# Transformer stack with several attention mixers, gated FFNs and split-precision matmuls

A Trainium2 kernel in raw Bass, and a series of changes to it. Each change is traced through the code, then its result is given.

The kernel walks one list of stages on every engine, each engine running its own part of a stage. Weight panels are loaded from the sync queue into raw buffers, and the scalar and vector engines split each panel into a high and a low part for the tensor engine, which accumulates in the eight PSUM banks of `ps`. Intermediate tiles share the SBUF buffers `arena` and `proj`, while `const` holds the identity, masks and rotary tables. In `mix_ab`, sixteen attention units pass through `SC`: eight add a relative-position bias from `BIAS`, eight add the top-k mask `MSK`. Semaphores with running counts order every hand-over between engines.

## The inputs

The reference program's inputs, by name, type and shape:

~~~text
x: float32 [1, 256, 1024]
n1_g: float32 [1, 1024]
ffn1_w_in: float32 [1, 1024, 5632]
ffn1_w_out: float32 [1, 2816, 1024]
n2_g: float32 [1, 1024]
w_in: float32 [1, 1024, 4936]
rel_bias: float32 [1, 8, 257]
w_branch_a: float32 [1, 512, 1024]
w_branch_b: float32 [1, 512, 1024]
w_out: float32 [1, 1024, 1024]
n3_g: float32 [1, 1024]
ffn2_w_in: float32 [1, 1024, 5632]
ffn2_w_out: float32 [1, 2816, 1024]
nf_g: float32 [1024]
norm_gains_2: float32 [4, 4, 1024]
sb_w_qkv_2: float32 [2, 1024, 3072]
sb_w_o_2: float32 [2, 1024, 1024]
conv_w_in_2: float32 [1, 1024, 3072]
conv_w_2: float32 [1, 3, 1024]
conv_w_out_2: float32 [1, 1024, 1024]
gla_w_in_2: float32 [1, 1024, 3088]
gla_w_gate_up_2: float32 [1, 16, 512]
gla_b_gate_2: float32 [1, 512]
gla_head_norm_2: float32 [1, 4, 256]
gla_w_o_2: float32 [1, 1024, 1024]
ffn_w_up_2: float32 [4, 1024, 4096]
ffn_w_down_2: float32 [4, 4096, 1024]
~~~

## The kernel

This version passes the check below. Parts that the changes do not touch are left out, as marked.

~~~python
from contextlib import ExitStack
import numpy as np
import concourse.bass as bass
from concourse import mybir
F32 = mybir.dt.float32
F32R = mybir.dt.float32r
ALU = mybir.AluOpType
ACT = mybir.ActivationFunctionType
AX_X = mybir.AxisListType.X
P = 128
SEQ = 256
NT = SEQ // P
D = 1024
KT = D // P
BANK = 512
PANELS = 4
PART = PANELS * BANK
EPS = 1e-6
FAR = -1.0e30
TAKEN = -3.0e38
FF1 = 2816
FF1_STEP = 256
FF1_ITERS = FF1 // FF1_STEP
FF2 = 4096
FF2_STEP = 512
FF2_ITERS = FF2 // FF2_STEP
DEPTH2 = 4
C_QB, C_QI, C_KB, C_KI, C_VB, C_WI = 0, 512, 1024, 1152, 1280, 1408
C_QA, C_KA, C_VA, C_GA, C_GB = 1536, 2048, 2560, 3072, 4096
PCOLS = 5120
ROPE_HEADS = 20
TOPK = 64
SPAN = 384
K_ID, K_ONES, K_GT, K_LT, K_LE, K_COS, K_SIN, KCOLS = 0, 128, 256, 384, 512, 576, 608, 640
ARENA = 6656
QK_BANKS = {"mix_ab": 9, "mix_sb": 8, "mix_conv": 8, "mix_gla": 4}
def stage_list():
    st = []
    cnt = {}
    def add(kind, **kw):
        kw["kind"] = kind
        st.append(kw)
        return kw
    def norm(to="y"):
        add("norm", to=to)
    norm(); add("trans"); add("gated"); add("add", scale=0.5)
    norm(); add("trans"); add("lin", doubles=5); add("mix_ab"); add("branch")
    add("trans"); add("out"); add("add", scale=1.0)
    norm(); add("trans"); add("gated"); add("add", scale=0.5)
    norm(to="x")
    for layer in range(DEPTH2):
        norm(); add("trans")
        kind = layer % 3
        add("lin", doubles=3)
# ... lines 55 to 117 left out
def constants():
    c = np.zeros((P, KCOLS), np.float32)
    p = np.arange(P)[:, None]
    f = np.arange(P)[None, :]
    c[:, K_ID:K_ID + P] = p == f
    c[:, K_ONES:K_ONES + P] = 1.0
    c[:, K_GT:K_GT + P] = p > f
    c[:, K_LT:K_LT + P] = p < f
    c[:, K_LE:K_LE + 64] = (p % 64) <= f[:, :64]
    inv = np.power(np.float32(500000.0), -np.arange(0, 16, 2, dtype=np.float32) / np.float32(16)).astype(np.float32)
    ang = (np.arange(SEQ, dtype=np.float32)[:, None] * inv[None, :]).astype(np.float32)
    cos = np.cos(ang).astype(np.float32).reshape(NT, P, 8)
    sin = np.sin(ang).astype(np.float32).reshape(NT, P, 8)
    for t in range(NT):
        c[:, K_COS + 16 * t:K_COS + 16 * t + 16] = np.concatenate([cos[t], cos[t]], 1)
        c[:, K_SIN + 16 * t:K_SIN + 16 * t + 16] = np.concatenate([-sin[t], sin[t]], 1)
    return c
def build(nc, x_in, w_parts, gains, const_in, bias_line, conv_w, gla_low, gla_up, gla_b, out):
    STAGES, TOTAL = stage_list()
    with ExitStack() as ctx:
        def sb(name, shape, dt=F32):
            return ctx.enter_context(nc.sbuf_tensor(name, shape, dt))
        def sem(name):
            return ctx.enter_context(nc.semaphore(name))
# ... lines 142 to 161 left out
        ps = ctx.enter_context(nc.psum_tensor("ps", [P, 8, BANK], F32))
        ident = const[:, K_ID:K_ID + P]
        Y = arena[:, 0:2048].rearrange("p (t d) -> p t d", t=NT)
        R = arena[:, 2048:3072].rearrange("p (t f) -> p t f", t=NT)
        H = arena[:, 3072:4096].rearrange("p (t f) -> p t f", t=NT)
        EG = arena[:, 4096:4608].rearrange("p (t f) -> p t f", t=NT)
        BIAS = arena[:, 4608:6656].rearrange("p (h k) -> p h k", h=8)
        ROPE_A = arena[:, 3584:3904].rearrange("p (h e) -> p h e", e=16)
        ROPE_B = arena[:, 3904:4224].rearrange("p (h e) -> p h e", e=16)
        REL = [proj[:, 0, 0:384], proj[:, 0, 384:768]]
        IXS = proj[:, 0, 768:1152]
        MSK = proj[:, 1, 0:384]
        SC = [proj[:, 0, 1536:1920], proj[:, 0, 1920:2304]]
        PTB = [proj[:, 1, 1536:1920], proj[:, 1, 1920:2304]]
        spare = [arena[:, 4096 + SPAN * i:4096 + SPAN * (i + 1)] for i in range(6)]
        spare += [proj[:, t, 3072 + SPAN * i:3072 + SPAN * (i + 1)] for t in range(NT) for i in range(5)]
        SA, SN, SL, SW = spare[0:4], spare[4:8], spare[8:12], spare[12:16]
        BT = arena[:, 0:2048].rearrange("p (k n) -> p k n", k=KT)
        HT = arena[:, 2048:4112].rearrange("p (k n) -> p k n", k=KT)
        AC = arena[:, 4112:6160].rearrange("p (k n) -> p k n", k=KT)
        GQK = arena[:, 0:2048]
        GC = arena[:, 2048:3072]
        GL = arena[:, 3072:4096]
        GQX = arena[:, 4096:5120]
        GQI = arena[:, 5120:6144]
        LOW = arena[:, 6144:6400]
        EL = arena[:, 6400:6416]
        GKN, GST = GQK[:, 0:1024], GL
        GK = [proj[:, 0, 3072:3328], proj[:, 0, 3328:3840], proj[:, 0, 3840:4608], proj[:, 1, 3072:4096]]
        GKS = proj[:, 1, 4096:5120]
        GS = proj[:, 0, 4608:5120]
        def acc_tile(t):
            return ps[:, 2 * t:2 * t + 2, :].rearrange("p b n -> p (b n)")
# ... lines 195 to 283 left out
        GAINS = TOTAL["gain"]
        class Slots:
            def __init__(self):
                self.n = [0, 0, 0, 0]
            def take(self, s):
                self.n[s] += 1
                return self.n[s] - 1
        class Steps:
            def __init__(self, eng, s):
                self.eng, self.s, self.n = eng, s, 0
            def __call__(self, ins):
                self.n += 1
                ins.then_inc(self.s, 1)
                self.eng.wait_ge(self.s, self.n)
        block = ctx.enter_context(nc.Block())
        @block.sync
        def _(sp):
            slots = Slots()
            gains_sent = [0]
            state = {"part": 0}
            def load_part(s, part, n):
                if not isinstance(n, int) or n >= 1:
                    sp.wait_ge(lo_ready[s], n)
                sp.dma_start(raw[s][:], w_parts[bass.ds(part, 1), :, :].rearrange("a p n -> (a p) n")
                             ).then_inc(raw_in[s], 16)
            def load_parts(slot_ids):
                for s in slot_ids:
                    load_part(s, state["part"], slots.take(s))
                    state["part"] += 1
            def loop_parts(slot_ids, first, last):
                base, part0 = list(slots.n), state["part"]
                with sp.Fori(first, last) as i:
                    for j, s in enumerate(slot_ids):
                        load_part(s, (i - first) * len(slot_ids) + (part0 + j), (i - first) + base[s])
                for s in slot_ids:
                    slots.n[s] += last - first
                state["part"] += (last - first) * len(slot_ids)
            def load_gains(upto):
                while gains_sent[0] < min(upto, GAINS):
                    q = gains_sent[0]
                    if q >= 2:
                        sp.wait_ge(gain_used, q - 1)
                    sp.dma_start(gain[:, q % 2, :], gains[q:q + 1, :].to_broadcast([P, D])
                                 ).then_inc(gain_in[q % 2], 16)
                    gains_sent[0] += 1
            load_gains(2)
            for s in STAGES:
                kind = s["kind"]
                if kind == "gated":
                    load_parts([0, 1, 2])
                    load_parts([0, 1, 2])
                    load_gains(s["n_gain"] + 2)
                    loop_parts([0, 1, 2], 2, FF1_ITERS)
                elif kind == "squared":
                    load_parts([0, 1, 2, 3])
                    load_parts([0, 1, 2, 3])
                    load_gains(s["n_gain"] + 2)
                    loop_parts([0, 1, 2, 3], 2, FF2_ITERS)
                elif kind == "lin":
                    load_parts([0, 1, 2, 3])
                    load_gains(s["n_gain"] + 2)
                    loop_parts([0, 1, 2, 3], 1, s["doubles"])
                elif kind in ("out", "branch"):
                    load_parts([0, 1, 2, 3])
                    load_gains(s["n_gain"] + 2)
                elif kind == "store":
                    sp.wait_ge(x_ready, NT * s["n_x"])
                    for t in range(NT):
                        sp.dma_start(out[t * P:(t + 1) * P, :], x[:, t, :]).then_inc(out_done, 16)
                    sp.wait_ge(out_done, 16 * NT)
        @block.scalar
        def _(act):
            slots = Slots()
            step = Steps(act, act_step)
            early = {"done": -1}
            act.dma_start(x[:], x_in.rearrange("(t p) d -> p t d", p=P)).then_inc(x_in_sem, 16)
            act.dma_start(const[:], const_in).then_inc(const_sem, 16)
            for dst, src in ((cw[:], conv_w), (wlow[:], gla_low), (wup[:], gla_up), (bgate[:], gla_b)):
                act.dma_start(dst, src).then_inc(small_sem, 16)
            def split_hi(s, n):
                act.wait_ge(raw_in[s], (n + 1) * 16)
                if not isinstance(n, int) or n >= 1:
                    act.wait_ge(w_used[s], n)
                nc.scalar.activation(whi[s][:], raw[s][:], ACT.Copy).then_inc(hi_ready[s], 1)
            def split_next(ids):
                for s in ids:
                    split_hi(s, slots.take(s))
            def split_early(index):
                for j in range(index + 1, len(STAGES)):
                    if STAGES[j]["kind"] in ("gated", "squared", "lin", "out", "branch"):
                        split_next([0, 1])
                        STAGES[j].setdefault("early", set()).add("act")
                        return
            def row_stat_log(s):
# ... lines 378 to 383 left out
            def ffn(index, s, iters, gated):
# ... lines 385 to 387 left out
                def hidden_hi(i):
                    act.wait_ge(ht_ready, i + (up0 + 1))
                    nc.scalar.activation(hhi[:, :, 0:kt, :], ps[:, 6:8, 0:kt * P].rearrange("p t (k n) -> p t k n", k=kt),
                                         ACT.Copy).then_inc(hhi_ready, 1)
                def activate(i):
                    act.wait_ge(up_ready, i + (up0 + 1))
                    if gated:
                        if not isinstance(i, int) or i >= 1:
                            act.wait_ge(h_ready, i + up0)
                        nc.scalar.activation(EG[:], ps[:, 4:6, 0:FF1_STEP], ACT.Exp, scale=-1.0).then_inc(gexp_ready, 1)
                    else:
                        if not isinstance(i, int) or i >= 1:
                            act.wait_ge(h_ready, i + up0)
                        nc.scalar.activation(R[:], ps[:, 4:6, :], ACT.Relu).then_inc(relu_ready, 1)
                def body(i, n):
# ... lines 403 to 407 left out
                    activate(i)
                if "act" not in s.get("early", ()):
                    split_next([0, 1])
                activate(0)
# ... lines 412 to 420 left out
            def lin(index, s):
                base = s["n_lin"]
                def evac(j, col):
                    act.wait_ge(lin_ready, j + (base + 1))
                    b = 4 + 2 * col
                    nc.scalar.activation(proj[:, :, bass.ds(j * BANK, BANK)], ps[:, b:b + 2, :], ACT.Copy).then_inc(lin_evac, 1)
                if "act" not in s.get("early", ()):
                    split_next([0, 1])
                n0 = list(slots.n)
# ... lines 430 to 443 left out
            def trans_hi(s):
                for b in range(4):
                    t, half = b // 2, b % 2
                    act.wait_ge(tr_ready, 4 * s["n_tr"] + b + 1)
                    nc.scalar.activation(xhi[:, 4 * half:4 * half + 4, t * P:(t + 1) * P],
                                         ps[:, b, :].rearrange("p (k n) -> p k n", k=4), ACT.Copy).then_inc(xhi_ready, 1)
            def copy_t(base, b, scale=1.0, dst=None):
                act.wait_ge(qk_tr, base + b + 1)
                d = dst if dst is not None else arena[:, b * BANK:(b + 1) * BANK]
                return nc.scalar.activation(d, ps[:, b % 4, :], ACT.Copy, scale=scale).then_inc(qk_act, 1)
            def mix_ab(s):
                act.wait_ge(lin_evac, s["n_lin"])
                g = proj[:, :, C_GA:C_GA + 2 * D]
                nc.scalar.activation(g, g, ACT.Exp, scale=-1.0).then_inc(sig_exp, 1)
                for b in range(0, 9, 2):
                    copy_t(0, b)
                for h in range(8):
                    act.wait_ge(ix_ready, h + 1)
                    if h >= 2:
                        act.wait_ge(ix_acc, h - 1)
                    nc.scalar.activation(REL[h % 2], ps[:, 4 + h % 4, 0:SPAN], ACT.Relu, scale=0.125).then_inc(ix_relu, 1)
                def exps(u):
                    act.wait_ge(nmax_ready, u + 1)
                    for t, (a, b) in enumerate(((256, 384), (0, 256))):
                        ins = nc.scalar.activation(SC[u % 2][:, a:b], SC[u % 2][:, a:b], ACT.Exp,
                                                   bias=unit_stat[:, 1, u % 2, t:t + 1],
                                                   accum_out=unit_stat[:, 2, u % 2, t:t + 1])
                    ins.then_inc(p_exp, 1)
                def pt_copy(u):
                    act.wait_ge(ptr_ready, u + 1)
                    if u >= 2:
                        act.wait_ge(pv_ready, u - 1)
                    nc.scalar.activation(PTB[u % 2], ps[:, 6 + u % 2, 0:SPAN], ACT.Copy).then_inc(pt_ready, 1)
                def o_hi(b):
                    act.wait_ge(pv_ready, 4 * b + 4)
                    nc.scalar.activation(xhi[:, 2 * b:2 * b + 2, :], ps[:, b, :].rearrange("p (k n) -> p k n", k=2),
                                         ACT.Copy).then_inc(xhi_ready, 1)
                for u in range(18):
                    if u < 16:
                        exps(u)
                    if 1 <= u < 17:
                        pt_copy(u - 1)
                    if u >= 2 and (u - 2) % 4 == 3:
                        o_hi((u - 2) // 4)
# ... lines 488 to 508 left out
            def sb_o_hi(u0, b):
                act.wait_ge(sbpv_ready, u0 + 4 * b + 4)
                nc.scalar.activation(xhi[:, 2 * b:2 * b + 2, :], ps[:, b, :].rearrange("p (k n) -> p k n", k=2),
                                     ACT.Copy).then_inc(xhi_ready, 1)
# ... lines 513 to 567 left out
            for index, s in enumerate(STAGES):
# ... lines 569 to 595 left out
                elif kind == "branch":
                    if "act" not in s.get("early", ()):
                        split_next([0, 1])
                    split_next([2, 3])
# ... lines 600 to 609 left out
        def _(dve):
            slots = Slots()
            step = Steps(dve, dve_step)
            def split_lo(s, n):
                dve.wait_ge(hi_ready[s], n + 1)
                nc.vector.tensor_tensor(wlo[s][:], raw[s][:], whi[s][:].bitcast(F32), ALU.subtract).then_inc(lo_ready[s], 1)
            def split_next(ids):
                for s in ids:
                    split_lo(s, slots.take(s))
            def split_early(index):
                for j in range(index + 1, len(STAGES)):
                    if STAGES[j]["kind"] in ("gated", "squared", "lin", "out", "branch"):
                        split_next([0, 1])
                        STAGES[j].setdefault("early", set()).add("dve")
                        return
            def row_stat(s, width, cols=NT):
# ... lines 626 to 635 left out
            def ffn(index, s, iters, gated):
# ... lines 637 to 639 left out
                def hidden_lo(i):
                    dve.wait_ge(hhi_ready, i + (up0 + 1))
                    nc.vector.tensor_tensor(hlo[:, :, 0:kt, :], ps[:, 6:8, 0:kt * P].rearrange("p t (k n) -> p t k n", k=kt),
                                            hhi[:, :, 0:kt, :].bitcast(F32), ALU.subtract).then_inc(hlo_ready, 1)
                def gate(i):
                    if not gated:
                        return
                    dve.wait_ge(gden_ready, i + (gt0 + 1))
                    nc.vector.reciprocal(EG[:], EG[:]).then_inc(grec_ready, 1)
                    dve.wait_ge(grec_ready, i + (gt0 + 1))
                    nc.vector.tensor_tensor(R[:, :, 0:FF1_STEP], ps[:, 4:6, 0:FF1_STEP], EG[:], ALU.mult).then_inc(gact_ready, 1)
                    dve.wait_ge(gact_ready, i + (gt0 + 1))
                    nc.vector.tensor_tensor(H[:, :, 0:FF1_STEP], ps[:, 4:6, FF1_STEP:2 * FF1_STEP], R[:, :, 0:FF1_STEP],
                                            ALU.mult).then_inc(h_ready, 1)
                def body(i, n):
# ... lines 655 to 659 left out
                    gate(i)
                if "dve" not in s.get("early", ()):
                    split_next([0, 1])
                gate(0)
# ... lines 664 to 672 left out
            def lin(index, s):
                if "dve" not in s.get("early", ()):
                    split_next([0, 1])
                n0 = list(slots.n)
# ... lines 677 to 681 left out
                split_next([2, 3])
                split_early(index)
            def x_lo(s, b, src):
                dve.wait_ge(xhi_ready, 4 * s["n_xt"] + b + 1)
                return src
            def copy_t(base, b, scale=1.0, dst=None):
                dve.wait_ge(qk_tr, base + b + 1)
                d = dst if dst is not None else arena[:, b * BANK:(b + 1) * BANK]
                if scale == 1.0:
                    nc.vector.tensor_copy(d, ps[:, b % 4, :]).then_inc(qk_dve, 1)
                else:
                    nc.vector.tensor_scalar(d, ps[:, b % 4, :], scale, None, ALU.mult).then_inc(qk_dve, 1)
            def mixed_lo(s, b):
                dve.wait_ge(xhi_ready, 4 * s["n_xt"] + b + 1)
                nc.vector.tensor_tensor(xlo[:, 2 * b:2 * b + 2, :], ps[:, b, :].rearrange("p (k n) -> p k n", k=2),
                                        xhi[:, 2 * b:2 * b + 2, :].bitcast(F32), ALU.subtract).then_inc(xlo_ready, 1)
            def mix_ab(s):
                dve.wait_ge(bias_sem, 16)
                step(nc.vector.memset(BIAS[0:64, :, 0:64], FAR))
                dve.wait_ge(lin_evac, s["n_lin"] - 10 + 3)
                step(nc.vector.tensor_scalar(wsc[:], proj[:, :, C_WI:C_WI + 8], 8.0 ** -0.5, None, ALU.mult))
                for b in range(1, 9, 2):
                    copy_t(0, b)
                for h in range(8):
                    dve.wait_ge(ix_relu, h + 1)
                    for t, (a, b) in enumerate(((256, 384), (0, 256))):
                        if h == 0:
                            ins = nc.vector.tensor_scalar(IXS[:, a:b], REL[0][:, a:b], wsc[:, t, 0:1], None, ALU.mult)
                        else:
                            ins = nc.vector.scalar_tensor_tensor(out=IXS[:, a:b], in0=REL[h % 2][:, a:b],
                                                                 scalar=wsc[:, t, h:h + 1], in1=IXS[:, a:b],
                                                                 op0=ALU.mult, op1=ALU.add)
                        if t == 0:
                            ins.then_inc(dve_step, 1)
                            step.n += 1
                    ins.then_inc(ix_acc, 1)
                    dve.wait_ge(dve_step, step.n)
                    dve.wait_ge(ix_acc, h + 1)
                step(nc.vector.memset(IXS[0:64, 192:256], FAR))
                step(nc.vector.memset(IXS[0:64, 320:384], FAR))
                for r in range(TOPK // 8):
                    for t, (a, b) in enumerate(((256, 384), (0, 256))):
                        ins = nc.vector.max(top8[:, t, :], IXS[:, a:b])
                        ins.then_inc(dve_step, 1)
                        step.n += 1
                    for t, (a, b) in enumerate(((256, 384), (0, 256))):
                        dve.wait_ge(dve_step, step.n - 1 + t if t == 0 else step.n - 1)
                        nc.vector.match_replace(IXS[:, a:b], top8[:, t, :], IXS[:, a:b], TAKEN).then_inc(dve_step, 1)
                        step.n += 1
                    dve.wait_ge(dve_step, step.n)
                step(nc.vector.tensor_scalar(MSK, IXS, TAKEN, 1.0, ALU.is_equal, ALU.subtract))
                step(nc.vector.tensor_scalar(MSK, MSK, -FAR, None, ALU.mult))
                dve.wait_ge(sig_den, 1)
                g = proj[:, :, C_GA:C_GA + 2 * D]
                step(nc.vector.reciprocal(g, g))
                def unit(u):
                    dve.wait_ge(score_ready, u + 1)
                    if u >= 2:
                        dve.wait_ge(ptr_ready, u - 1)
                    bank = ps[:, 4 + u % 2, :]
                    if u < 8:
                        step(nc.vector.scalar_tensor_tensor(out=SC[u % 2][:, 0:256], in0=bank[:, 0:256], scalar=0.125,
                                                            in1=BIAS[:, u, 255::-1], op0=ALU.mult, op1=ALU.add))
                        nc.vector.scalar_tensor_tensor(out=SC[u % 2][:, 256:384], in0=bank[:, 256:384], scalar=0.125,
                                                       in1=BIAS[:, u, 127::-1], op0=ALU.mult, op1=ALU.add
                                                       ).then_inc(biased, 1)
                    else:
                        nc.vector.scalar_tensor_tensor(out=SC[u % 2], in0=bank[:, 0:SPAN], scalar=0.125, in1=MSK,
                                                       op0=ALU.mult, op1=ALU.add).then_inc(biased, 1)
                    dve.wait_ge(biased, u + 1)
                    nc.vector.reduce_max(unit_stat[:, 0, u % 2, 0:1], SC[u % 2][:, 256:384], AX_X)
                    step(nc.vector.reduce_max(unit_stat[:, 0, u % 2, 1:2], SC[u % 2][:, 0:256], AX_X))
                    nc.vector.tensor_scalar(unit_stat[:, 1, u % 2, :], unit_stat[:, 0, u % 2, :], -1.0, None, ALU.mult
                                            ).then_inc(nmax_ready, 1)
                for u in range(18):
                    if u < 16:
                        unit(u)
                    if 1 <= u < 17:
                        dve.wait_ge(p_exp, u)
                        nc.vector.reciprocal(unit_stat[:, 3, (u - 1) % 2, :], unit_stat[:, 2, (u - 1) % 2, :]
                                             ).then_inc(rden_ready, 1)
                    if u >= 2 and (u - 2) % 4 == 3:
                        mixed_lo(s, (u - 2) // 4)
# ... lines 765 to 774 left out
            def mix_sb(s):
# ... lines 776 to 779 left out
                for u in range(18):
# ... lines 781 to 797 left out
                    if v >= 3 and (v - 3) % 4 == 3 and u < 18:
                        mixed_lo(s, (v - 3) // 4 - 0) if (v - 3) // 4 < 3 else None
                mixed_lo(s, 3)
            def mix_conv(s):
# ... lines 802 to 824 left out
            def mix_gla(s):
# ... lines 826 to 828 left out
                for j in range(4):
                    dve.wait_ge(gate_ps, j // 2 + 1)
                    ins = nc.vector.tensor_scalar(GC[:, j * 256:(j + 1) * 256], ps[:, 5 + j // 2, (j % 2) * 256:(j % 2 + 1) * 256],
                                                  bgate[:, j:j + 1], None, ALU.add)
                    if j < 3:
                        step(ins)
# ... lines 835 to 840 left out
                step(nc.vector.tensor_tensor_scan(GL, GQX, GC, 0.0, ALU.mult, ALU.add))
                nc.vector.tensor_scalar(GC, GL, 1.0 / 16.0, None, ALU.mult).then_inc(cum_ready, 1)
                dve.wait_ge(cum_ready, 1)
                c16 = GC.rearrange("p (b n) -> p b n", n=16)
                c64 = GC.rearrange("p (c n) -> p c n", n=64)
                nc.vector.tensor_tensor(GQX.rearrange("p (b n) -> p b n", n=16), c16, c16[:, :, 7:8].to_broadcast([P, 64, 16]),
                                        ALU.subtract).then_inc(gdiff_ready, 1)
                for a in range(4):
                    w = 16 * (a + 1)
                    nc.vector.tensor_tensor(GK[a].rearrange("p (c n) -> p c n", n=w),
                                            c64[:, :, 16 * a + 7:16 * a + 8].to_broadcast([P, 16, w]), c64[:, :, 0:w],
                                            ALU.subtract).then_inc(gdiff_ready, 1)
                nc.vector.tensor_tensor(GKS.rearrange("p (c n) -> p c n", n=64), c64[:, :, 63:64].to_broadcast([P, 16, 64]), c64,
# ... lines 854 to 870 left out
                for half in (0, 64):
                    for a in range(4):
                        w = 16 * (a + 1)
                        o = GS[half:half + w, :].rearrange("p (g n) -> p g n", n=64)[:, :, 16 * a:16 * a + 16]
                        i0 = ps[half:half + w, 4, :].rearrange("p (g n) -> p g n", n=64)[:, :, 16 * a:16 * a + 16]
                        m = const[half:half + w, K_LE + 16 * a:K_LE + 16 * a + 16].unsqueeze(1).to_broadcast([w, 8, 16])
                        ins = nc.vector.tensor_tensor(o, i0, m, ALU.mult)
                        if not (half == 64 and a == 3):
# ... lines 879 to 909 left out
            for index, s in enumerate(STAGES):
                kind = s["kind"]
                q = s["n_gain"]
                if kind == "norm":
# ... lines 914 to 919 left out
                    row_stat(s, D)
                    dst, done = (Y, y_ready) if s["to"] == "y" else (x, x_ready)
                    for t in range(NT):
                        ins = nc.vector.scalar_tensor_tensor(out=dst[:, t, :], in0=x[:, t, :], scalar=stat[:, 7, t:t + 1],
                                                             in1=gain[:, q % 2, :], op0=ALU.mult, op1=ALU.mult)
                        ins.then_inc(done, 1)
                    dve.wait_ge(done, NT * (s["n_y"] if s["to"] == "y" else s["n_x"]) + NT)
                    dve.sem_inc(gain_used, 1)
                elif kind == "addnorm":
# ... lines 929 to 943 left out
                elif kind == "trans":
                    for b in range(4):
                        t, half = b // 2, b % 2
                        dve.wait_ge(xhi_ready, 4 * s["n_xt"] + b + 1)
                        part = (slice(None), slice(4 * half, 4 * half + 4), slice(t * P, (t + 1) * P))
                        nc.vector.tensor_tensor(xlo[part], ps[:, b, :].rearrange("p (k n) -> p k n", k=4),
                                                xhi[part].bitcast(F32), ALU.subtract).then_inc(xlo_ready, 1)
# ... lines 951 to 956 left out
                elif kind in ("out", "branch"):
                    if "dve" not in s.get("early", ()):
                        split_next([0, 1])
                    split_next([2, 3])
                    split_early(index)
                    if kind == "branch":
                        branch(s)
                elif kind == "mix_ab":
                    mix_ab(s)
                elif kind == "mix_sb":
                    mix_sb(s)
                elif kind == "mix_conv":
                    mix_conv(s)
                elif kind == "mix_gla":
                    mix_gla(s)
        @block.gpsimd
        def _(pool):
            step = Steps(pool, pool_step)
            line = bass.AP(tensor=bias_line.tensor, offset=0, ap=[[1, P], [383, 8], [1, 256]])
            pool.dma_start(BIAS, line).then_inc(bias_sem, 16)
            pool.wait_ge(const_sem, 16)
            def squared(s):
                up0 = s["n_up"]
                def square(i):
                    pool.wait_ge(relu_ready, i + (s["n_sq"] + 1))
                    if not isinstance(i, int) or i >= 1:
                        pool.wait_ge(ht_ready, i + up0)
                    nc.gpsimd.tensor_tensor(H[:], R[:], R[:], ALU.mult).then_inc(h_ready, 1)
                square(0)
                with pool.Fori(1, FF2_ITERS) as i:
                    square(i)
            def gated(s):
                ones = const[:, K_ONES:K_ONES + 1].unsqueeze(1).to_broadcast([P, NT, FF1_STEP])
                def den(i):
                    pool.wait_ge(gexp_ready, i + (s["n_gt"] + 1))
                    nc.gpsimd.tensor_tensor(EG[:], EG[:], ones, ALU.add).then_inc(gden_ready, 1)
                den(0)
                with pool.Fori(1, FF1_ITERS) as i:
                    den(i)
            def mix_ab(s):
                pool.wait_ge(lin_evac, s["n_lin"] - 10 + 3)
                for t in range(NT):
                    v = proj[:, t, 0:ROPE_HEADS * 64].rearrange("p (h e) -> p h e", e=64)
                    cos = const[:, K_COS + 16 * t:K_COS + 16 * t + 16].unsqueeze(1).to_broadcast([P, ROPE_HEADS, 16])
                    step(nc.gpsimd.tensor_tensor(ROPE_A, v[:, :, 0:16], cos, ALU.mult))
                    for half in (0, 8):
                        sin = const[:, K_SIN + 16 * t + half:K_SIN + 16 * t + half + 8].unsqueeze(1).to_broadcast([P, ROPE_HEADS, 8])
                        step(nc.gpsimd.tensor_tensor(ROPE_B[:, :, half:half + 8], v[:, :, 8 - half:16 - half], sin, ALU.mult))
                    nc.gpsimd.tensor_tensor(v[:, :, 0:16], ROPE_A, ROPE_B, ALU.add).then_inc(rope_done, 1)
                    pool.wait_ge(rope_done, t + 1)
                pool.wait_ge(sig_exp, 1)
                g = proj[:, :, C_GA:C_GA + 2 * D]
                nc.gpsimd.tensor_scalar(g, g, 1.0, None, ALU.add).then_inc(sig_den, 1)
                for u in range(16):
                    pool.wait_ge(rden_ready, u + 1)
                    for t, (a, b) in enumerate(((256, 384), (0, 256))):
                        nc.gpsimd.tensor_scalar(SC[u % 2][:, a:b], SC[u % 2][:, a:b], unit_stat[:, 3, u % 2, t:t + 1], None,
                                                ALU.mult).then_inc(p_ready, 1)
            def mix_sb(s):
                u0 = 16 * s["n_sb"]
                causal = const[:, K_LT:K_LT + P].unsqueeze(1).to_broadcast([P, 2, P])
                def diagonal(buf):
                    return buf.rearrange("p (b n) -> p b n", n=P)[:, 0:3:2, :]
                for u in range(18):
                    if u < 16:
                        pool.wait_ge(sp_ready, u0 + u + 1)
                        nc.gpsimd.tensor_tensor(diagonal(SN[u % 4]), diagonal(SN[u % 4]), causal, ALU.mult).then_inc(spm_ready, 1)
                    v = u - 2
                    if v >= 0:
                        pool.wait_ge(w_exp, u0 + v + 1)
                        nc.gpsimd.tensor_tensor(diagonal(SW[v % 4]), diagonal(SW[v % 4]), causal, ALU.mult).then_inc(w_ready, 1)
            def mix_gla(s):
                pool.wait_ge(swish_exp, 1)
                e = proj[:, :, 0:D]
                nc.gpsimd.tensor_scalar(e, e, 1.0, None, ALU.add).then_inc(swish_den, 1)
                pool.wait_ge(qk_act, s["n_qka"] + 2)
                pool.wait_ge(qk_dve, s["n_qkd"] + 2)
                pool.wait_ge(gx_ready, 1)
                nc.gpsimd.tensor_tensor(GQI, GQI, GQK[:, 0:1024], ALU.mult).then_inc(qk_pool, 1)
                pool.wait_ge(gx_ready, 7)
                nc.gpsimd.tensor_tensor(GKS, GKS, GQK[:, 1024:2048], ALU.mult).then_inc(qk_pool, 1)
            for s in STAGES:
                kind = s["kind"]
# ... lines 1040 to 1047 left out
                elif kind == "mix_conv":
                    pool.wait_ge(lin_evac, s["n_lin"])
                    nc.gpsimd.tensor_tensor(proj[:, 1, D:2 * D], proj[:, 1, D:2 * D], proj[:, 1, 2 * D:3 * D], ALU.mult
                                            ).then_inc(cu_pool, 1)
                elif kind == "mix_gla":
                    mix_gla(s)
        @block.tensor
        def _(pe):
            slots = Slots()
            pe.wait_ge(const_sem, 16)
            def split_mm(out_ap, a_hi, a_lo, w_slot, panel, first, last):
                wh = whi[w_slot][:, panel * BANK:(panel + 1) * BANK]
# ... lines 1060 to 1084 left out
            def done_mark(sem_done, n_wait, ins_sem):
                pass
# ... lines 1087 to 1094 left out
                def down(i, n, first, last):
                    pe.wait_ge(hlo_ready, i + (up0 + 1))
                    wide(dslots, n, lambda t, k: hhi[:, t, k, :], lambda t, k: hlo[:, t, k, :], kt, first, last)
# ... lines 1098 to 1157 left out
            def turn_y(s):
                for t in range(NT):
                    pe.wait_ge(y_ready, 2 * (s["n_y"] - 1) + t + 1)
                    for half in range(2):
# ... lines 1162 to 1164 left out
                        ins.then_inc(tr_ready, 1)
            def turn_tiles(s, columns, before=None):
                for b in range(len(columns) // 2):
                    if before is not None:
# ... lines 1169 to 1182 left out
            def wait_tiles(s, nb):
                pe.wait_ge(qk_act, s["n_qka"] + (nb + 1) // 2)
                pe.wait_ge(qk_dve, s["n_qkd"] + nb // 2)
            def tile_of(i):
                return arena[:, i * 256:(i + 1) * 256]
            def mix_ab(s):
                jobs0 = s["n_lin"] - 10
                columns = [P * j for j in range(10)] + [C_QA + P * j for j in range(8)]
                def before(b):
                    if b == 0:
                        pe.wait_ge(rope_done, NT)
                    if b == 5:
                        pe.wait_ge(lin_evac, jobs0 + 5)
                nb = turn_tiles(s, columns, before)
                wait_tiles(s, nb)
                def scores(bank, q, k, r):
                    qt, kt = tile_of(q)[64 * r:64 * r + 64, :], tile_of(k)[64 * r:64 * r + 64, :]
                    nc.tensor.matmul(ps[:, bank, 0:256], qt[:, P:2 * P], kt, start=True, stop=True)
                    return nc.tensor.matmul(ps[:, bank, 256:384], qt[:, 0:P], kt[:, 0:P], start=True, stop=True)
                pe.wait_ge(lin_evac, s["n_lin"])
                for h in range(8):
                    if h >= 4:
                        pe.wait_ge(ix_relu, h - 3)
                    scores(4 + h % 4, 4 + h // 2, 9, h % 2).then_inc(ix_ready, 1)
                pe.wait_ge(ix_relu, 8)
                for u in range(18):
                    if u < 16:
                        if u >= 2:
                            pe.wait_ge(biased, u - 1)
                        if u < 8:
                            ins = scores(4 + u % 2, 10 + u // 2, 14 + u // 2, u % 2)
                        else:
                            ins = scores(4 + u % 2, (u - 8) // 2, 8, u % 2)
                        ins.then_inc(score_ready, 1)
                    v = u - 1
                    if 0 <= v < 16:
                        pe.wait_ge(p_ready, 2 * v + 2)
                        if v >= 2:
                            pe.wait_ge(pt_ready, v - 1)
                        bank = 6 + v % 2
                        nc.tensor.transpose(ps[:, bank, 0:128], SC[v % 2][:, 256:384], ident)
                        nc.tensor.transpose(ps[:, bank, 128:256], SC[v % 2][:, 0:128], ident)
                        nc.tensor.transpose(ps[:, bank, 256:384], SC[v % 2][:, 128:256], ident).then_inc(ptr_ready, 1)
                    v = u - 2
                    if v >= 0:
                        pe.wait_ge(pt_ready, v + 1)
                        c = C_VA + 64 * v if v < 8 else C_VB + 64 * (v % 2)
                        pair, r = v // 2, v % 2
                        o = ps[64 * r:64 * r + 64, pair // 2, (pair % 2) * 256:(pair % 2 + 1) * 256]
                        nc.tensor.matmul(o, proj[:, 0, c:c + 64], PTB[v % 2][:, 0:256], start=True, stop=False)
                        nc.tensor.matmul(o[:, 128:256], proj[:, 1, c:c + 64], PTB[v % 2][:, 256:384], start=False, stop=True
                                         ).then_inc(pv_ready, 1)
            def mix_sb(s):
# ... lines 1236 to 1240 left out
                for u in range(20):
# ... lines 1242 to 1250 left out
                    if 0 <= v < 16:
# ... lines 1252 to 1256 left out
                        nc.tensor.matmul(bank[:, 0:256], gt, n1[:, 0:256], start=True, stop=False)
                        nc.tensor.matmul(bank[:, 128:256], ones, n1[:, 256:384], start=False, stop=True).then_inc(suf_ready, 1)
                    v = u - 4
                    if v >= 0:
# ... lines 1261 to 1351 left out
def tall(w, cols):
    n = w.shape[1] // cols
    return w.reshape(2, PANELS, P, n, cols).transpose(3, 0, 2, 1, 4).reshape(n * 2, P, PANELS * cols)
def flat(w):
    return w.reshape(w.shape[0] // 256, 2, P, D).transpose(0, 2, 1, 3).reshape(-1, P, 2 * D)
def kernel(x, n1_g, ffn1_w_in, ffn1_w_out, n2_g, w_in, rel_bias, w_branch_a, w_branch_b, w_out, n3_g,
# ... lines 1358 to 1362 left out
    def gated_parts(wi, wo):
        gate, up = wi[:, :FF1], wi[:, FF1:]
        both = np.concatenate([gate.reshape(D, FF1_ITERS, 1, FF1_STEP), up.reshape(D, FF1_ITERS, 1, FF1_STEP)], 2)
        u = tall(both.reshape(D, FF1_ITERS * BANK), BANK).reshape(FF1_ITERS, 2, P, PART)
        d = flat(wo).reshape(FF1_ITERS, 1, P, PART)
        return np.concatenate([u, d], 1).reshape(-1, P, PART)
    def squared_parts(wi, wo):
        u = tall(wi, BANK).reshape(FF2_ITERS, 2, P, PART)
        d = flat(wo).reshape(FF2_ITERS, 2, P, PART)
        return np.concatenate([u, d], 1).reshape(-1, P, PART)
    w = w_in[0]
    qa, ka, va, qb, kb, vb, qi, ki, wi, ga, gb = np.split(
        w, [512, 1024, 1536, 2048, 2176, 2304, 2816, 2880, 2888, 3912], axis=1)
    qb = qb.reshape(D, 2, 4, 64).transpose(0, 2, 1, 3).reshape(D, 512)
    w_mix = np.concatenate([qb, qi, kb, ki, ki, vb, wi, np.zeros((D, C_QA - C_WI - 8), w.dtype),
                            qa, ka, va, ga, gb], axis=1)
    w_b = w_branch_b[0].reshape(2, 4, 64, D).transpose(1, 0, 2, 3).reshape(512, D)
    parts = [gated_parts(ffn1_w_in[0], ffn1_w_out[0]), tall(w_mix, BANK), flat(w_branch_a[0]), flat(w_b),
             tall(w_out[0], BANK), gated_parts(ffn2_w_in[0], ffn2_w_out[0])]
    mixers = [(sb_w_qkv_2[0], sb_w_o_2[0]), (conv_w_in_2[0], conv_w_out_2[0]),
              (gla_w_in_2[0][:, :3072], gla_w_o_2[0]), (sb_w_qkv_2[1], sb_w_o_2[1])]
    gain_list = [n1_g[0], n2_g[0], n3_g[0], nf_g]
    for layer in range(DEPTH2):
        wi_l, wo_l = mixers[layer]
        parts += [tall(wi_l, BANK), tall(wo_l, BANK), squared_parts(ffn_w_up_2[layer], ffn_w_down_2[layer])]
        g = norm_gains_2[layer]
        gain_list += [g[0]] + ([gla_head_norm_2[0].reshape(D)] if layer % 3 == 2 else []) + [g[1], g[2], g[3]]
    rel = rel_bias[0]
    arrays = {
        "x": x[0],
        "w_parts": np.concatenate(parts, 0),
        "gains": np.stack(gain_list),
        "const_in": constants(),
        "bias_line": np.concatenate([rel[:, 1:257], np.repeat(rel[:, 256:257], 127, axis=1)], axis=1),
        "conv_w": conv_w_2[0].reshape(3, KT, P).transpose(2, 1, 0),
        "gla_low": gla_w_in_2[0][:, 3072:].reshape(KT, P, 16).transpose(1, 0, 2),
        "gla_up": gla_w_gate_up_2[0],
        "gla_b": gla_b_gate_2[0].reshape(4, P).transpose(1, 0),
    }
    nc = _bacc.Bacc("TRN2", target_bir_lowering=False, num_devices=1)
    feeds, aps = {}, []
    for name, a in arrays.items():
        a = np.ascontiguousarray(a)
        feeds["in_" + name] = a
        aps.append(nc.dram_tensor("in_" + name, a.shape, mybir.dt.from_np(a.dtype), kind="ExternalInput").ap())
    out = nc.dram_tensor("out_0", (SEQ, D), F32, kind="ExternalOutput").ap()
    build(nc, *aps, out)
    r = _run(nc, [feeds], core_ids=[0])
    return r.results[0]["out_0"].reshape(1, SEQ, D)
~~~

## The check

Each version is built for the chip and then run in the instruction-level simulator with its race detector on. The run must end, and the outputs must be finite and agree with the reference within bounds. A version can fail by a data race (a PSUM bank conflict among them), a semaphore race, a deadlock, NaN or inf, wrong values, a read of memory that it has not written, or a refusal by the build. The simulator fills memory that was never written with NaN and refuses most reads of bytes that still belong to an earlier tile.

## Change 1, to the kernel above

~~~diff
--- before.py
+++ after.py
@@ -741,9 +741,9 @@
                     bank = ps[:, 4 + u % 2, :]
                     if u < 8:
                         step(nc.vector.scalar_tensor_tensor(out=SC[u % 2][:, 0:256], in0=bank[:, 0:256], scalar=0.125,
-                                                            in1=BIAS[:, u, 255::-1], op0=ALU.mult, op1=ALU.add))
+                                                            in1=BIAS[:, u, :], op0=ALU.mult, op1=ALU.add))
                         nc.vector.scalar_tensor_tensor(out=SC[u % 2][:, 256:384], in0=bank[:, 256:384], scalar=0.125,
-                                                       in1=BIAS[:, u, 127::-1], op0=ALU.mult, op1=ALU.add
+                                                       in1=BIAS[:, u, 128:256], op0=ALU.mult, op1=ALU.add
                                                        ).then_inc(biased, 1)
                     else:
                         nc.vector.scalar_tensor_tensor(out=SC[u % 2], in0=bank[:, 0:SPAN], scalar=0.125, in1=MSK,
@@ -994,6 +994,7 @@
                 with pool.Fori(1, FF1_ITERS) as i:
                     den(i)
             def mix_ab(s):
+                pool.wait_ge(const_sem, 16)
                 pool.wait_ge(lin_evac, s["n_lin"] - 10 + 3)
                 for t in range(NT):
                     v = proj[:, t, 0:ROPE_HEADS * 64].rearrange("p (h e) -> p h e", e=64)
@@ -1393,7 +1394,7 @@
         "w_parts": np.concatenate(parts, 0),
         "gains": np.stack(gain_list),
         "const_in": constants(),
-        "bias_line": np.concatenate([rel[:, 1:257], np.repeat(rel[:, 256:257], 127, axis=1)], axis=1),
+        "bias_line": np.concatenate([np.repeat(rel[:, 256:257], 127, axis=1), rel[:, 256:0:-1]], axis=1),
         "conv_w": conv_w_2[0].reshape(3, KT, P).transpose(2, 1, 0),
         "gla_low": gla_w_in_2[0][:, 3072:].reshape(KT, P, 16).transpose(1, 0, 2),
         "gla_up": gla_w_gate_up_2[0],
~~~

The change reverses each head's row of `bias_line` on the host, reads `BIAS` in ascending columns in `unit`, and adds a wait on `const_sem` to the Pool `mix_ab`. Two things are to be checked: whether `BIAS[p, u, k]`, loaded from line offset p + k, holds the bias of query row p and key k, and whether the `memset` of `BIAS[0:64, :, 0:64]` covers the keys to be masked.

Each new row of `bias_line` is 127 copies of `rel` entry 256 followed by entries 256 down to 1, so element j is entry min(383 - j, 256). The load puts element p + k in `BIAS[p, u, k]`. For row p of the first query tile and key c, `BIAS[:, u, 128:256]` reads k = 128 + c, entry 255 - p - c. The removed lines gave that pair entry 128 + p - c. Row p therefore holds the bias of row 127 - p: row 0, key 0 takes entry 255 in place of 128. The read of all columns has its rows mirrored in the same way.

The `memset` fills columns 0 to 63 of rows 0 to 63. The fills of `IXS` show which keys those rows must not see: 192 to 255 in the second tile, 64 to 127 in the first. Ascending reads put `FAR` on keys 0 to 63 of the second tile, and the read from column 128 meets no `FAR`.

The mirrored line comes first, in the load that the `memset` waits for on `bias_sem`. Then rows 0 to 63 also weigh keys 64 to 127 in their softmax, so their outputs are wrong.

Verdict: it gives wrong values.

Result: the version gave wrong values.

~~~text
output 0 (1, 256, 1024): relative error 1.352e-01 (under 2e-2 is asked for); farthest at (0, 32, 499): -3.4211316108703613 for -0.48472273349761963
~~~

## Change 2, to the kernel above

~~~diff
--- before.py
+++ after.py
@@ -974,7 +974,6 @@
             step = Steps(pool, pool_step)
             line = bass.AP(tensor=bias_line.tensor, offset=0, ap=[[1, P], [383, 8], [1, 256]])
             pool.dma_start(BIAS, line).then_inc(bias_sem, 16)
-            pool.wait_ge(const_sem, 16)
             def squared(s):
                 up0 = s["n_up"]
                 def square(i):
@@ -986,14 +985,14 @@
                 with pool.Fori(1, FF2_ITERS) as i:
                     square(i)
             def gated(s):
-                ones = const[:, K_ONES:K_ONES + 1].unsqueeze(1).to_broadcast([P, NT, FF1_STEP])
                 def den(i):
                     pool.wait_ge(gexp_ready, i + (s["n_gt"] + 1))
-                    nc.gpsimd.tensor_tensor(EG[:], EG[:], ones, ALU.add).then_inc(gden_ready, 1)
+                    nc.gpsimd.tensor_scalar(EG[:], EG[:], 1.0, None, ALU.add).then_inc(gden_ready, 1)
                 den(0)
                 with pool.Fori(1, FF1_ITERS) as i:
                     den(i)
             def mix_ab(s):
+                pool.wait_ge(const_sem, 16)
                 pool.wait_ge(lin_evac, s["n_lin"] - 10 + 3)
                 for t in range(NT):
                     v = proj[:, t, 0:ROPE_HEADS * 64].rearrange("p (h e) -> p h e", e=64)
~~~

The change replaces the broadcast `ones` operand in the Pool `gated` with the immediate 1.0 and moves Pool's wait on `const_sem` from the block's start into `mix_ab`. Two things are to be checked: whether every Pool read of `const` comes after the wait in `mix_ab`, and whether the `tensor_scalar` leaves in `EG` the same sum, under the same `gexp_ready` and `gden_ready` order, as the `tensor_tensor` did.

Pool's printed reads of `const` stood in three places: `ones` in `gated`, `cos` and `sin` in `mix_ab`, `causal` in `mix_sb`. The first is gone; `squared` touches only `R` and `H`, and the `BIAS` load reads `bias_line`. Pool takes `STAGES` in order, and `stage_list` adds `mix_ab` before its `for layer in range(DEPTH2)` loop, with no `mix_sb` ahead of it. The wait on `const_sem` is the first line of `mix_ab`, so `cos`, `sin` and the later `causal` all follow it. The scalar queue issues the `const` load before any wait of its own, and no other printed line adds to `const_sem`.

The column `K_ONES` was filled with 1.0, so `EG + ones` and `EG + 1.0` are the same fp32 sum, written in place over the same two tiles of 256 columns. `den(i)` still waits for `gexp_ready` at `i + (s["n_gt"] + 1)` and adds one to `gden_ready` on completion. One call outside the loop and ten inside make 11 increments, as many as `FF1_ITERS`, so the vector engine's waits before its reciprocal are met in step.

Verdict: it passes the check.

Result: the version passed the check.

## Change 3, to the kernel above

~~~diff
--- before.py
+++ after.py
@@ -741,9 +741,9 @@
                     bank = ps[:, 4 + u % 2, :]
                     if u < 8:
                         step(nc.vector.scalar_tensor_tensor(out=SC[u % 2][:, 0:256], in0=bank[:, 0:256], scalar=0.125,
-                                                            in1=BIAS[:, u, 255::-1], op0=ALU.mult, op1=ALU.add))
+                                                            in1=BIAS[:, u, :], op0=ALU.mult, op1=ALU.add))
                         nc.vector.scalar_tensor_tensor(out=SC[u % 2][:, 256:384], in0=bank[:, 256:384], scalar=0.125,
-                                                       in1=BIAS[:, u, 127::-1], op0=ALU.mult, op1=ALU.add
+                                                       in1=BIAS[:, u, 128:256], op0=ALU.mult, op1=ALU.add
                                                        ).then_inc(biased, 1)
                     else:
                         nc.vector.scalar_tensor_tensor(out=SC[u % 2], in0=bank[:, 0:SPAN], scalar=0.125, in1=MSK,
~~~

The change makes both `scalar_tensor_tensor` calls on the `u < 8` path of `unit` read `BIAS` in ascending columns, with `bias_line` and its load left as they are. Two things are to be checked: whether column k of `BIAS[:, u, :]` holds the bias of key k for each query row, and whether the `memset` of `BIAS[0:64, :, 0:64]` lands on the keys to be masked.

`bias_line` holds `rel` entries 1 to 256 and then 127 copies of entry 256, and the load puts element p + k in `BIAS[p, u, k]`, so that cell is entry min(p + k + 1, 256). The line grows with k, whereas the distance from a query to its key shrinks as the key rises. The removed descending reads turned this round: key c of the first query tile took entry 128 + p - c. The new read from column 128 takes min(p + 129 + c, 256). Row 0, key 10 gets entry 139 in place of 118, and no pair of the first tile agrees, since 129 + c never equals 128 - c.

`BIAS[0:64, :, 0:64]` receives `FAR`. The `IXS` fills show the keys to hide from rows 0 to 63: 64 to 127 in the first tile, 192 to 255 in the second. The ascending full read lays `FAR` on keys 0 to 63, and the read of columns 128 to 255 meets none.

Both faults enter in the same `scalar_tensor_tensor` calls. Rows 0 to 63 of the first tile then give weight to keys 64 to 127, and the attention output of those rows is wrong.

Verdict: it gives wrong values.

Result: the version gave wrong values.

~~~text
output 0 (1, 256, 1024): relative error 1.338e-01 (under 2e-2 is asked for); farthest at (0, 32, 499): -3.4633893966674805 for -0.48472273349761963
~~~

## Change 4, to the kernel above

~~~diff
--- before.py
+++ after.py
@@ -974,7 +974,6 @@
             step = Steps(pool, pool_step)
             line = bass.AP(tensor=bias_line.tensor, offset=0, ap=[[1, P], [383, 8], [1, 256]])
             pool.dma_start(BIAS, line).then_inc(bias_sem, 16)
-            pool.wait_ge(const_sem, 16)
             def squared(s):
                 up0 = s["n_up"]
                 def square(i):
~~~

The change removes Pool's wait on `const_sem`, leaving its reads of `const` without a direct wait on that load. Two things are to be checked: whether the wait on `gexp_ready` in `gated` orders the read of `ones` after the `const` load through the engines behind it, and whether the wait on `lin_evac` does the same for the `cos` and `sin` reads in `mix_ab`.

The tensor block begins with `pe.wait_ge(const_sem, 16)`, so each of its increments follows the whole `const` load. Among them are the four of `tr_ready` that `turn_y` attaches for a `trans` stage. On the scalar engine `trans_hi` waits for `tr_ready` at `4 * s["n_tr"] + b + 1`. `stage_list` puts norm and trans ahead of the first `gated`, so in the scalar engine's program that wait stands before the `ACT.Exp` that adds to `gexp_ready`. Pool's `den` waits for that count before it reads `ones`. The chain is load, tensor wait, transpose, scalar wait, exponential, Pool.

In `mix_ab` Pool waits for `lin_evac` at `s["n_lin"] - 10 + 3`, the third evacuation of its ten-job projection. The scalar engine makes those increments in `evac`, again behind its earlier `tr_ready` waits, so `cos` and `sin` are also read after the load. Pool has moreover already passed `gexp_ready` in the first `gated`, which precedes `mix_ab` in `STAGES`. The `causal` reads of `mix_sb` stand later still in the same stream. Every read of `const` on Pool has an ordered path from the load.

Verdict: it passes the check.

Result: the version passed the check.

## Change 5, on top of change 2

~~~diff
--- before.py
+++ after.py
@@ -992,7 +992,6 @@
                 with pool.Fori(1, FF1_ITERS) as i:
                     den(i)
             def mix_ab(s):
-                pool.wait_ge(const_sem, 16)
                 pool.wait_ge(lin_evac, s["n_lin"] - 10 + 3)
                 for t in range(NT):
                     v = proj[:, t, 0:ROPE_HEADS * 64].rearrange("p (h e) -> p h e", e=64)
~~~

The change removes the wait on `const_sem` from the Pool `mix_ab`, so that Pool no longer waits on that semaphore directly. Two things are to be checked: whether the wait on `lin_evac` in `mix_ab` orders the `cos` and `sin` reads after the `const` load through the tensor engine's own wait, and whether the `causal` reads in `mix_sb` are ordered after that load too.

In `mix_ab` Pool first waits for `lin_evac`, which the scalar engine raises when an `evac` activation completes. Before that projection `stage_list` has `norm(); add("trans")`, and the scalar engine's `trans_hi` waits there for `tr_ready`. The tensor engine raises `tr_ready` in `turn_y`, whose transposes stand after `pe.wait_ge(const_sem, 16)`, the first wait of its block. The only printed source of the full 16 is the `const` load. So the load precedes the transposes, these the scalar engine's wait, that wait the later `evac`, and `evac` the reads of `cos` and `sin`. Each step is a semaphore wait or program order on one engine.

`mix_sb` reads `causal` from the `K_LT` columns. `stage_list` adds `mix_ab` before the loop over layers and no `mix_sb` ahead of it, and Pool takes `STAGES` in order. Its multiplications therefore stand behind the `lin_evac` wait already passed, and behind their own waits on `sp_ready` and `w_exp`. In the version it starts from, `gated` adds the immediate 1.0 and `squared` uses only `R` and `H`, so no earlier Pool instruction reads `const`. All its reads remain ordered.

Verdict: it passes the check.

Result: the version passed the check.

## Change 6, on top of change 2

~~~diff
--- before.py
+++ after.py
@@ -1392,7 +1392,7 @@
         "w_parts": np.concatenate(parts, 0),
         "gains": np.stack(gain_list),
         "const_in": constants(),
-        "bias_line": np.concatenate([rel[:, 1:257], np.repeat(rel[:, 256:257], 127, axis=1)], axis=1),
+        "bias_line": np.concatenate([np.repeat(rel[:, 256:257], 127, axis=1), rel[:, 256:0:-1]], axis=1),
         "conv_w": conv_w_2[0].reshape(3, KT, P).transpose(2, 1, 0),
         "gla_low": gla_w_in_2[0][:, 3072:].reshape(KT, P, 16).transpose(1, 0, 2),
         "gla_up": gla_w_gate_up_2[0],
~~~

The change reverses each head's row of `bias_line` on the host and leaves the load and reads of `BIAS` as they are. Two things are to be checked: whether the reversed reads `BIAS[:, u, 255::-1]` and `BIAS[:, u, 127::-1]` give each query row and key its own bias from the new line, and whether each row keeps the 383 elements that the load's head step assumes.

Element j of the new line is `rel` entry min(383 - j, 256), and the load puts element p + k in `BIAS[p, u, k]`. `BIAS[:, u, 127::-1]` takes k = 127 - c for key c, so row p of the first query tile gets entry min(256 - p + c, 256). With the removed line the same read gave 128 + p - c. Writing d for p - c, the entry is 256 - d, capped at 256, where 128 + d belongs. The two meet only at d = 64. Row 10, key 0 gets entry 246 in place of 138, and every key at or beyond the row's own position gets entry 256. The full read, with d = 128 + p - c, has the same exchange.

The 127 copies and the 256 entries of `rel[:, 256:0:-1]` make 383 elements per head, so the head step in `[383, 8]` still starts each head at its own row. The `FAR` fill of columns 0 to 63 still meets keys 64 to 127 and 192 to 255 through the descending reads.

Mask and heads are right, but nearly every visible pair adds another distance's bias, so the softmax weights of units 0 to 7 are wrong.

Verdict: it gives wrong values.

Result: the version gave wrong values.

~~~text
output 0 (1, 256, 1024): relative error 5.153e-02 (under 2e-2 is asked for); farthest at (0, 51, 919): -5.044053077697754 for -4.072541236877441
~~~
